# A change to a kernel

A Trainium2 kernel in raw Bass. Each change is traced through the code before it is run; then its result is given, and at the end why.

## The inputs

From the reference program:

~~~python
D_MODEL = 1024
BATCH = 1
SEQ = 256
DEPTH = 2
N_A_LAYERS = DEPTH // 2
N_B_LAYERS = DEPTH - N_A_LAYERS
NSA_HEADS = 16
NSA_HEAD_DIM = D_MODEL // NSA_HEADS
NSA_KV_GROUPS = 2
NSA_HEADS_PER_GROUP = NSA_HEADS // NSA_KV_GROUPS
NSA_KV_WIDTH = NSA_KV_GROUPS * NSA_HEAD_DIM
NSA_GATE_WIDTH = 3 * NSA_HEADS
NSA_IN_WIDTH = D_MODEL + 6 * NSA_KV_WIDTH + NSA_GATE_WIDTH
CMP_BLOCK = 32
CMP_STRIDE = 16
CMP_MLP_HIDDEN = 128
SLC_BLOCK = 64
SLC_TOPK = 16
WINDOW = 512
NSA_Q_BLOCK = 64
FORCE_BONUS = 1000.0
DIFF_HEADS = 8
DIFF_HEAD_DIM = D_MODEL // (2 * DIFF_HEADS)
DIFF_V_DIM = 2 * DIFF_HEAD_DIM
DIFF_Q_BLOCK = 128
ROPE_THETA = 500000.0
ROPE_FRACTION = 4
D_FF = 2816
DEEPNORM_ALPHA = (2 * DEPTH) ** 0.25
DEEPNORM_BETA = (8 * DEPTH) ** -0.25
NORM_EPS = 1e-5
NEG = -1e30
kernel_name = 'yoco_nsa_diffattn_macaron_deepnorm'
~~~

The reference program's inputs, by name, type and shape:

~~~text
x: float32 [1, 256, 1024]
ffn1_w_gate: float32 [2, 1024, 2816]
ffn1_w_up: float32 [2, 1024, 2816]
ffn1_w_down: float32 [2, 2816, 1024]
ffn2_w_gate: float32 [2, 1024, 2816]
ffn2_w_up: float32 [2, 1024, 2816]
ffn2_w_down: float32 [2, 2816, 1024]
ln_g: float32 [2, 3, 1024]
ln_b: float32 [2, 3, 1024]
a_w_in: float32 [1, 1024, 1840]
a_cmp_pos_k: float32 [1, 32, 64]
a_cmp_w1_k: float32 [1, 2048, 128]
a_cmp_b1_k: float32 [1, 128]
a_cmp_w2_k: float32 [1, 128, 64]
a_cmp_pos_v: float32 [1, 32, 64]
a_cmp_w1_v: float32 [1, 2048, 128]
a_cmp_b1_v: float32 [1, 128]
a_cmp_w2_v: float32 [1, 128, 64]
a_w_out: float32 [1, 1024, 1024]
b_w_kv_shared: float32 [1024, 2048]
b_w_q: float32 [1, 1024, 1024]
b_lambda_q1: float32 [1, 64]
b_lambda_k1: float32 [1, 64]
b_lambda_q2: float32 [1, 64]
b_lambda_k2: float32 [1, 64]
b_subln_g: float32 [1, 128]
b_w_out: float32 [1, 1024, 1024]
~~~

## The kernel

This version passes the check below. Parts that the changes do not touch are left out, as marked.

~~~python
from contextlib import ExitStack
import concourse.bass as bass
from concourse import mybir
F32 = mybir.dt.float32
F32R = mybir.dt.float32r
BF16 = mybir.dt.bfloat16
ALU = mybir.AluOpType
ACT = mybir.ActivationFunctionType
AX = mybir.AxisListType
P = 128
SEQ, D, FF, DEPTH = 256, 1024, 2816, 2
TOKS = SEQ // P
# ... lines 13 to 31 left out
G_FULL = FF // 512
HALF = FF - 512 * G_FULL
UNITS_GU = 4 * G_FULL + 2
UNITS_DOWN = FT // 2
UNITS_FFN = UNITS_GU + UNITS_DOWN
DOWN_GROUPS = [[0, 1, 2], [3, 4, 5, 6], [7, 8, 9, 10]]
assert HALF == 256 and DOWN_GROUPS[-1][-1] == UNITS_DOWN - 1
STAGES = ["ffn0", "nsa_in", "nsa_out", "ffn1", "kv", "ffn2", "diff_q", "diff_out", "ffn3"]
STAGE_UNITS = {"nsa_in": 8, "nsa_out": 4, "kv": 8, "diff_q": 4, "diff_out": 4}
STAGE_UNITS.update({f"ffn{i}": UNITS_FFN for i in range(4)})
NORM_OF = {"ffn0": 0, "nsa_out": 1, "ffn1": 2, "ffn2": 3, "diff_out": 4, "ffn3": 5}
def attention_jobs(heads_per_turn):
    jobs, turns = [], []
    for tok in range(TOKS):
        for share in range(2):
            h0 = share * heads_per_turn
            per_job = 2 - tok
            sets = [list(range(h, h + per_job)) for h in range(h0, h0 + heads_per_turn, per_job)]
            jobs += [(len(turns), tok, heads, heads is sets[-1]) for heads in sets]
            turns.append((tok, share))
# ... lines 52 to 58 stand in the diff
    for i in range(len(jobs) + 3):
        yield i, i < len(jobs), 0 <= i - 2 < len(jobs), i - 3
def ends_turn(jobs, j, turn):
    return j >= 0 and jobs[j][3] and jobs[j][0] == turn
def jobs_through(jobs, turn):
    return sum(job[0] <= turn for job in jobs)
def count_events():
    unit, fill, turn = {}, {}, []
    n = 0
    for stage in STAGES:
        unit[stage] = n
        n += STAGE_UNITS[stage]
    e = 1
    for stage in STAGES:
# ... lines 73 to 83 left out
    for stage in STAGES:
# ... lines 85 to 87 left out
        if stage == "nsa_in":
# ... lines 89 to 91 left out
            four("qr", "nsa", 0)
            for i, _, tr, pv in job_steps(NSA_JOBS):
                if i == 0:
                    pair("q", 1)
                if tr:
                    turn.append(("p", "nsa", i - 2))
                if i == 3:
                    turn.append(("pc",))
                if 3 <= i < 7:
                    turn.append(("qr", "nsa", 1, i - 3))
                if i == TILE0_DONE["nsa"]:
                    pair("x", "nsa_o", 0)
            pair("x", "nsa_o", 1)
        if stage == "diff_q":
            for name in ("kr", "ks"):
                for tok in range(TOKS):
                    four(name, "diff", tok)
            four("qr", "diff", 0)
            for i, _, tr, pv in job_steps(DIFF_JOBS):
                if tr:
                    turn.append(("p", "diff", i - 2))
                for part in LATE_PARTS.get(i, ()):
                    turn.append(("qr", "diff", 1, part))
                if i == TILE0_DONE["diff"]:
                    pair("x", "diff_o", 0)
            pair("x", "diff_o", 1)
        if stage in NORM_OF and stage != "ffn3":
# ... lines 119 to 122 left out
UNIT_OF, FILL_OF, TURN_OF, SPLIT_OF = count_events()
def units_through(stage, g):
    if stage.startswith("ffn"):
        in_stage = min(4 * (g + 1), UNITS_GU) if g <= G_FULL else UNITS_FFN
    else:
        in_stage = 4 * (g + 1)
    return UNIT_OF[stage] + in_stage
TILE0_FILLS = {(s, g): e // TOKS + 1 for (s, g, tok), e in FILL_OF.items() if tok == 0}
N_UNITS = UNIT_OF["ffn3"] + UNITS_FFN
def unit_shape(n):
    stage = [s for s in STAGES if UNIT_OF[s] <= n][-1]
    j = n - UNIT_OF[stage]
    if stage.startswith("ffn"):
        return (4, 512) if j < 4 * G_FULL else (8, HALF) if j < UNITS_GU else (2, D)
    if stage in ("nsa_out", "diff_out"):
# ... lines 138 to 141 left out
def build_program(nc, x_in, const, squares_in, w_gates, w_ups, w_downs, ln_g, ln_b, w_in, w_out_a, cmp_pos, cmp_w1, cmp_b1,
                  cmp_w2, w_kv, w_q, lambdas, subln_g, w_out_b, out):
    with ExitStack() as ctx:
        def sb(name, shape, dt=F32, scope=ctx):
            return scope.enter_context(nc.sbuf_tensor(name, shape, dt))
        def sem(name):
            return ctx.enter_context(nc.semaphore(name))
# ... lines 149 to 155 left out
        norm_gb = sb("norm_gb", [P, 2, D])
        probs = norm_gb[:].rearrange("p a c -> p (a c)")[:, 0:1536].rearrange("p (j c) -> p j c", j=3)
        w1k = norm_gb[:].rearrange("p a (b h) -> p (a b) h", h=HID)
# ... lines 159 to 171 left out
        mean_var = sb("mean_var", [P, TOKS, 2])
        rstd = sb("rstd", [P, TOKS, 2])
# ... lines 174 to 191 left out
        nsa = ExitStack()
        with nsa:
            kv_a = sb("kv_a", [P, TOKS, KV_COLS], scope=nsa)
            nq = sb("nq", [P, TOKS, D], scope=nsa)
            nqs = sb("nqs", [P, NSA_HEADS, SEQ], F32R, nsa)
            nks = sb("nks", [P, 2, 2, NSA_GROUPS, SEQ], F32R, nsa)
            blk = sb("blk", [P, 2, CMP_BLOCK // 2, NSA_GROUPS * N_CMP], scope=nsa)
            w1v = sb("w1v", [P, CMP_BLOCK // 2, HID], scope=nsa)
            hid = sb("hid", [P, 2, NSA_GROUPS * N_CMP], scope=nsa)
            hid_rep = sb("hid_rep", [P, NSA_GROUPS, 8, 16], scope=nsa)
            kcb = sb("kcb", [P, NSA_GROUPS, 2, 16], scope=nsa)
            vcb = sb("vcb", [P, NSA_GROUPS, 8, DH], scope=nsa)
            cs = sb("cs", [P, TOKS, NSA_HEADS, 16], scope=nsa)
            cmax = sb("cmax", [P, TOKS, NSA_HEADS], scope=nsa)
            csum = sb("csum", [P, TOKS, NSA_HEADS], scope=nsa)
            pct = sb("pct", [P, 4, P], scope=nsa)
            gate = sb("gate", [P, TOKS, 3 * NSA_HEADS], scope=nsa)
# ... lines 209 to 235 left out
        hi_ready = sem("hi_ready")
        lo_ready = sem("lo_ready")
        unit_used = sem("unit_used")
        tile0_full = sem("tile0_full")
        half_full = sem("half_full")
        half_ready = sem("half_ready")
        acc_free = sem("acc_free")
        silu_done = sem("silu_done")
        tr_full = sem("tr_full")
        tr_hi = sem("tr_hi")
        tr_free = [sem(f"tr_free{bank}") for bank in range(2)]
        beside_hi = sem("beside_hi")
        beside_ready = sem("beside_ready")
        k_dup = sem("k_dup")
# ... lines 250 to 255 stand in the diff
        hid_ready = sem("hid_ready")
        cmp_full = sem("cmp_full")
        cmp_ready = sem("cmp_ready")
        cs_full = sem("cs_full")
        cs_shifted = sem("cs_shifted")
        cs_copied = sem("cs_copied")
        cexp_done = sem("cexp_done")
        gate_exp = sem("gate_exp")
        score_full = sem("score_full")
        max_ready = sem("max_ready")
        exp_done = sem("exp_done")
        turn_full = sem("turn_full")
        turn_read = sem("turn_read")
# ... lines 269 to 295 left out
        def _(sp):
# ... lines 297 to 300 left out
            def load(n, src, freed=None):
                if freed is not None:
                    sp.wait_ge(lo_ready, freed)
                elif n >= SLOTS:
                    sp.wait_ge(lo_ready, n - SLOTS + 1)
                sp.dma_start(weights(raw, n), src).then_inc(raw_in[n % SLOTS], 16)
            def load_ffn(stage):
                i = int(stage[3])
                n0 = UNIT_OF[stage]
# ... lines 310 to 322 left out
                for j in range(UNITS_DOWN):
                    load(n0 + UNITS_GU + j, rows(wd, 2 * P * j, 2, 0, D))
            def load_columns(stage, w, chunks):
                n = UNIT_OF[stage]
# ... lines 327 to 330 left out
            def load_rows(stage, w):
                for j in range(KT // 2):
                    load(UNIT_OF[stage] + j, rows(w, 2 * P * j, 2, 0, D))
            load_ffn("ffn0")
            load_columns("nsa_in", w_in, [(D, 512), (D + 512, KV_COLS - 512), (0, 512), (512, 512)])
            load_rows("nsa_out", w_out_a)
# ... lines 337 to 340 left out
            load_rows("diff_out", w_out_b)
            load_ffn("ffn3")
            sp.wait_ge(x_ready, 2 * len(NORM_OF) - 1)
# ... lines 344 to 350 left out
        def _(pool):
            step = [0]
            def link(ins):
                step[0] += 1
                ins.then_inc(pool_step, 1)
                pool.wait_ge(pool_step, step[0])
# ... lines 357 to 359 left out
                             (w2_sb[:], cmp_w2.rearrange("b h d -> h b d")),
                             (lam_in[:], lambdas.partition_broadcast(P)), (sub_g[:], subln_g.partition_broadcast(P))):
                pool.dma_start(dst, src).then_inc(small_in, 16)
            def load_norm(k):
                if k:
                    pool.wait_ge(x_ready, 2 * k)
                if k in (1, 4):
                    kind, jobs = ("nsa", NSA_JOBS) if k == 1 else ("diff", DIFF_JOBS)
                    pool.wait_ge(tr_full, TURN_OF["p", kind, len(jobs) - 1] + 1)
                for j, w in enumerate((ln_g, ln_b)):
                    pool.dma_start(norm_gb[:, j, :], w[k].partition_broadcast(P)).then_inc(norm_in, 16)
            def inverse_root(k):
                for tok in range(TOKS):
                    pool.wait_ge(stats_ready, 2 * k + tok + 1)
# ... lines 374 to 379 stand in the diff
                link(pool.tensor_tensor(a, r, bc(cos2[:, tok:tok + 1, :], P, heads, ROT), ALU.mult))
                link(pool.tensor_tensor(b, r, bc(sin2[:, tok:tok + 1, :], P, heads, ROT), ALU.mult))
                link(pool.tensor_tensor(v[:, :, 0:h], a[:, :, 0:h], b[:, :, h:ROT], ALU.subtract))
                return pool.tensor_tensor(v[:, :, h:ROT], b[:, :, 0:h], a[:, :, h:ROT], ALU.add)
            def split_units(n0, n1):
                for n in range(n0, n1):
                    slot, (k, c) = n % SLOTS, unit_shape(n)
                    pool.wait_ge(raw_in[slot], 16 * (n // SLOTS + 1))
                    pool.wait_ge(unit_used, n - SLOTS + 1)
                    hi = w_hi[:, slot, 0:k * c]
                    pool.tensor_copy(hi, raw[:, slot, 0:k * c]).then_inc(hi_ready, 1)
                    pool.wait_ge(hi_ready, n + 1)
                    pool.tensor_tensor(w_lo[:, slot, 0:k * c], raw[:, slot, 0:k * c], hi.bitcast(F32),
                                       ALU.subtract).then_inc(lo_ready, 1)
            def heads_of(v, tok, c0, heads):
                return v[:, tok, c0:c0 + heads * DH].rearrange("p (h d) -> p h d", d=DH)
            link(pool.memset(half_pow[:], -0.5))
# ... lines 397 to 399 left out
            pool.wait_ge(x_ready, 2)
            pool.dma_start(w1k, cmp_w1[0].rearrange("(l p) h -> p l h", p=P)).then_inc(w1_in, 16)
            pool.dma_start(w1v[:], cmp_w1[1].rearrange("(l p) h -> p l h", p=P)).then_inc(w1_in, 16)
            for tok in range(TOKS):
# ... lines 404 to 409 left out
                link(rotate(heads_of(kv_a, tok, KS, 2), tok, 2))
# ... lines 411 to 419 left out
            split_units(UNIT_OF["nsa_out"], UNIT_OF["nsa_out"] + 4)
            load_norm(1)
            inverse_root(1)
            load_norm(2)
            inverse_root(2)
            for tok in range(TOKS):
                pool.wait_ge(acc_free, FILL_OF["kv", 0, tok] + 1)
                if tok:
                    pool.wait_ge(rope_done, 5)
                rotate(heads_of(k_nat, tok, 0, 16), tok, 16).then_inc(rope_done, 1)
            load_norm(3)
            inverse_root(3)
            for tok in range(TOKS):
                pool.wait_ge(acc_free, FILL_OF["diff_q", 0, tok] + 1)
# ... lines 434 to 443 stand in the diff
            load_norm(5)
            inverse_root(5)
        @block.scalar
        def _(act):
            def split_unit(n, slot, in_count, used):
                act.wait_ge(raw_in[slot], in_count)
                if used is not None:
                    act.wait_ge(unit_used, used)
                k, c = unit_shape(n)
                act.activation(w_hi[:, slot, 0:k * c], raw[:, slot, 0:k * c], ACT.Copy).then_inc(hi_ready, 1)
            def split_units(n0, n1):
                for n in range(n0, min(n1, N_UNITS)):
                    split_unit(n, n % SLOTS, 16 * (n // SLOTS + 1), n - SLOTS + 1 if n >= SLOTS else None)
            def high_part(name, dst):
                act.wait_ge(tr_full, TURN_OF[name] + 1)
                act.activation(dst, trb[:, TURN_OF[name] % 2].rearrange("p (k c) -> p k c", c=P), ACT.Copy).then_inc(
                    tr_hi, 1)
            def copy_turned(name, dst):
                t = TURN_OF[name]
                act.wait_ge(tr_full, t + 1)
                act.activation(dst, trb[:, t % 2].rearrange("p (k c) -> p k c", c=P), ACT.Copy).then_inc(
                    tr_free[t % 2], 1)
            def copy_heads(name, tok, part, dst):
                copy_turned((*name, tok, part), dst[:, 4 * part:4 * part + 4, tok * P:(tok + 1) * P])
            def split_beside(k):
                act.wait_ge(rope_done, k + 1)
                dst, src = beside[k][:, :, 0, :], rotated[k]
                if len(src.shape) == 4:
                    for m in range(2):
                        ins = act.activation(dst[:, 2 * m:2 * m + 2], src[:, m], ACT.Copy)
# ... lines 474 to 479 stand in the diff
            def ffn_stage(stage, pending):
                n0, e0, t0 = UNIT_OF[stage], FILL_OF[stage, 0, 0], TURN_OF["h", stage, 0, 0]
                pending()
                def silu(tok, c):
                    act.activation(sil[:, tok, 0:c], acc[:, 2 * tok, 0:c], ACT.Silu).then_inc(silu_done, 1)
                def h_high(t, bank, g, tok, k):
                    act.wait_ge(tr_full, t + 1)
                    act.activation(ht_hi[:, bass.ds(4 * g, k), tok * P:(tok + 1) * P],
                                   trb[:, bank, 0:k * P].rearrange("p (k c) -> p k c", c=P),
                                   ACT.Copy).then_inc(tr_hi, 1)
                with act.Fori(0, G_FULL - 1) as g:
                    act.wait_ge(tile0_full, g + TILE0_FILLS[stage, 0])
                    silu(0, 512)
# ... lines 493 to 498 left out
                    h_high(2 * g + t0, t0 % 2, g, 0, 4)
                    h_high(2 * g + (t0 + 1), (t0 + 1) % 2, g, 1, 4)
                for g in (G_FULL - 1, G_FULL):
                    c = 512 if g < G_FULL else HALF
                    filled(act, stage, g, 0)
                    silu(0, c)
                    n = n0 + 4 * (g + 1)
                    split_units(n, n + c // 128 - 1)
                    if g == G_FULL:
                        h_high(t0 + 2 * g, t0 % 2, g, 0, c // P)
                    filled(act, stage, g, 1)
                    silu(1, c)
                    split_units(n + c // 128 - 1, n + c // 128)
# ... lines 512 to 518 stand in the diff
            def exps(kind, jobs, i, base):
                turn, tok, heads, _ = jobs[i]
                width = P * (tok + 1)
                act.wait_ge(max_ready, base + i + 1)
                if i >= 3:
                    act.wait_ge(tr_full, TURN_OF["p", kind, i - 3] + 1)
                k = 0
                for h in heads:
                    for m in range(2):
                        ins = act.activation(probs[:, i % 3, k * width:(k + 1) * width],
                                             score_bank[i % 3][:, k * width:(k + 1) * width], ACT.Exp,
                                             bias=neg_max[:, i % 3, k:k + 1],
                                             accum_out=sums[:, tok, m, h:h + 1])
                        k += 1
# ... lines 533 to 536 left out
            split_units(0, 4)
            ffn_stage("ffn0", lambda: x_high("start", 1))
            n0 = UNIT_OF["nsa_in"]
            x_high("ffn0", 1)
            split_units(n0 + 4, n0 + 8)
# ... lines 542 to 554 left out
            for tok in range(TOKS):
                ins = act.activation(gate[:, tok, :], kv_a[:, tok, GT:GT + 48], ACT.Exp, scale=-1.0)
            ins.then_inc(gate_exp, 1)
            for part in range(4):
                copy_heads(("qr", "nsa"), 0, part, nqs)
# ... lines 560 to 562 left out
            compressed_exp(0)
            for i, sc, tr, pv in job_steps(NSA_JOBS):
                if tr:
                    copy_p("nsa", i - 2, npt)
                if i == 3:
                    copy_turned(("pc",), pct[:])
                if 3 <= i < 7:
                    copy_heads(("qr", "nsa"), 1, i - 3, nqs)
                if sc:
                    exps("nsa", NSA_JOBS, i, 0)
                if i == 1:
                    compressed_exp(1)
                    split_beside(3)
                if i == TILE0_DONE["nsa"]:
# ... lines 577 to 583 stand in the diff
            n0 = UNIT_OF["kv"]
            x_high("ffn1", 1)
            split_units(n0 + 4, n0 + 12)
            ffn_stage("ffn2", lambda: None)
            n0 = UNIT_OF["diff_q"]
            x_high("ffn2", 1)
            for k in range(4, 6):
                split_beside(k)
            act.wait_ge(lam_sum, 1)
            act.activation(lam[:, 0:2], lam[:, 0:2], ACT.Exp).then_inc(lam_exp, 1)
            for part in (0, 2):
                copy_heads(("kr", "diff"), 0, part, dks[:, 0])
            split_beside(6)
            for part in (0, 2):
                copy_heads(("kr", "diff"), 1, part, dks[:, 0])
            for tok in range(TOKS):
                for part in (0, 2):
                    copy_heads(("ks", "diff"), tok, part, dks[:, 1])
            for part in (0, 2):
                copy_heads(("qr", "diff"), 0, part, dqs)
            split_beside(7)
            for i, sc, tr, pv in job_steps(DIFF_JOBS):
                if tr:
                    copy_p("diff", i - 2, dpt)
                for part in LATE_PARTS.get(i, ()):
# ... lines 609 to 622 stand in the diff
        @block.vector
        def _(dve):
            step = [0]
            def link(ins):
                step[0] += 1
                ins.then_inc(dve_step, 1)
                dve.wait_ge(dve_step, step[0])
            def split_unit(n, slot, ready):
                dve.wait_ge(hi_ready, ready)
                k, c = unit_shape(n)
                dve.tensor_tensor(w_lo[:, slot, 0:k * c], raw[:, slot, 0:k * c],
                                  w_hi[:, slot, 0:k * c].bitcast(F32), ALU.subtract).then_inc(lo_ready, 1)
            def split_units(n0, n1):
                for n in range(n0, min(n1, N_UNITS)):
                    split_unit(n, n % SLOTS, n + 1)
            def low_part(name, hi, lo):
                t = TURN_OF[name]
                dve.wait_ge(tr_hi, SPLIT_OF[name] + 1)
                dve.tensor_tensor(lo, trb[:, t % 2].rearrange("p (k c) -> p k c", c=P), hi.bitcast(F32),
                                  ALU.subtract).then_inc(tr_free[t % 2], 1)
# ... lines 643 to 646 left out
            def split_beside(k):
                dve.wait_ge(beside_hi, k + 1)
                hi, lo, src = beside[k][:, :, 0, :], beside[k][:, :, 1, :], rotated[k]
                if len(src.shape) == 4:
                    for m in range(2):
                        ins = dve.tensor_tensor(lo[:, 2 * m:2 * m + 2], src[:, m],
                                                hi[:, 2 * m:2 * m + 2].bitcast(F32), ALU.subtract)
                else:
                    ins = dve.tensor_tensor(lo, src, hi.bitcast(F32), ALU.subtract)
# ... lines 656 to 658 left out
                dve.wait_ge(tr_full, t + 1)
                dve.tensor_copy(dst, trb[:, t % 2].rearrange("p (k c) -> p k c", k=k)).then_inc(tr_free[t % 2], 1)
            def norm(stage, tok):
                k = NORM_OF[stage]
                group = G_FULL + 1 if stage.startswith("ffn") else 0
                e = FILL_OF[stage, group, tok]
                filled(dve, stage, group, tok)
                dve.scalar_tensor_tensor(y[:, tok, :], x[:, tok, :], ALPHA,
                                         acc[:, 2 * tok:2 * tok + 2].rearrange("p a c -> p (a c)"),
                                         ALU.mult, ALU.add).then_inc(acc_free, 1)
                dve.wait_ge(acc_free, e + 1)
                for half in range(2):
                    ins = dve.bn_stats(stats[:, tok, half, :], y[:, tok, half * 512:(half + 1) * 512])
                link(ins)
# ... lines 673 to 681 stand in the diff
                n0, e0, s0 = UNIT_OF[stage], FILL_OF[stage, 0, 0], SPLIT_OF["h", stage, 0, 0]
                t0 = TURN_OF["h", stage, 0, 0]
                i0 = 2 * (G_FULL + 1) * int(stage[3])
                pending()
                def gated(i, tok, c):
                    dve.wait_ge(silu_done, i + 1)
                    dve.scalar_tensor_tensor(h_nat[:, tok, 0:c], sil[:, tok, 0:c], 0.5, acc[:, 2 * tok + 1, 0:c],
                                             ALU.mult, ALU.mult).then_inc(acc_free, 1)
                def h_low(s, bank, g, tok, k):
                    dve.wait_ge(tr_hi, s + 1)
                    dve.tensor_tensor(ht_lo[:, bass.ds(4 * g, k), tok * P:(tok + 1) * P],
                                      trb[:, bank, 0:k * P].rearrange("p (k c) -> p k c", c=P),
                                      ht_hi[:, bass.ds(4 * g, k), tok * P:(tok + 1) * P].bitcast(F32),
                                      ALU.subtract).then_inc(tr_free[bank], 1)
# ... lines 696 to 704 left out
                for g in (G_FULL - 1, G_FULL):
# ... lines 706 to 708 left out
                    split_units(n, n + c // 128 - 1)
# ... lines 710 to 712 left out
                    split_units(n + c // 128 - 1, n + c // 128)
# ... lines 714 to 716 left out
                split_units(n0 + UNITS_GU + 4, n0 + UNITS_FFN)
                norm(stage, 0)
                split_units(n0 + UNITS_FFN, n0 + UNITS_FFN + 2)
                if stage != "ffn3":
                    x_low(stage, 0)
                split_units(n0 + UNITS_FFN + 2, n0 + UNITS_FFN + 3)
# ... lines 723 to 726 left out
                split_units(n0 + UNITS_FFN + 3, n0 + UNITS_FFN + 4)
            def last_norm():
                tok, k, e = 1, NORM_OF["ffn3"], FILL_OF["ffn3", G_FULL + 1, 1]
                halves = [slice(half * 512, (half + 1) * 512) for half in range(2)]
                for half, cols in enumerate(halves):
# ... lines 732 to 735 left out
                    ins = dve.scalar_tensor_tensor(y[:, tok, cols], x[:, tok, cols], ALPHA, acc[:, 2 * tok + half],
                                                   ALU.mult, ALU.add)
                    link(ins)
                    ins = dve.bn_stats(stats[:, tok, half, :], y[:, tok, cols])
                link(ins)
                dve.bn_aggr(mean_var[:, tok, :], stats[:, tok].rearrange("p a b -> p (a b)")).then_inc(stats_ready, 1)
                dve.wait_ge(stats_ready, 2 * k + tok + 1)
                dve.wait_ge(norm_in, 32 * (k + 1))
                for cols in halves:
                    ins = dve.scalar_tensor_tensor(y[:, tok, cols], y[:, tok, cols], mean_var[:, tok, 0:1],
                                                   norm_gb[:, 0, cols], ALU.subtract, ALU.mult)
                link(ins)
                dve.wait_ge(rstd_ready, 2 * k + tok + 1)
                for cols in halves:
                    dve.scalar_tensor_tensor(x[:, tok, cols], y[:, tok, cols], rstd[:, tok, 1:2], norm_gb[:, 1, cols],
                                             ALU.mult, ALU.add).then_inc(half_ready, 1)
            def out_stage(stage):
                n = UNIT_OF[stage] + 4
                norm(stage, 0)
                split_units(n, n + 2)
                x_low(stage, 0)
                split_units(n + 2, n + 3)
                norm(stage, 1)
                split_units(n + 3, n + 4)
# ... lines 760 to 772 left out
            split_units(0, 4)
            ffn_stage("ffn0", lambda: x_low("start", 1))
            n0 = UNIT_OF["nsa_in"]
# ... lines 776 to 781 left out
            link(dve.memset(kcb[:], 0.0))
            for tok in range(TOKS):
# ... lines 784 to 786 left out
                split_units(n0 + 4 + 2 * tok, n0 + 6 + 2 * tok)
            for k in range(2):
                split_beside(k)
            for b in range(2):
                t = TURN_OF["kc", b]
                dve.wait_ge(tr_full, t + 1)
                for g in range(NSA_GROUPS):
                    for r in range(2):
                        rr = slice(r * DH, (r + 1) * DH)
                        lanes = trb[rr, t % 2, g * SEQ:(g + 1) * SEQ].rearrange("p (c l r) -> p c l r", l=8, r=2)
                        for a in range(2):
                            ins = dve.tensor_tensor(
                                blk[rr, b, 8 * a:8 * a + 8, g * N_CMP:(g + 1) * N_CMP],
                                lanes[:, a:a + N_CMP, :, r].rearrange("p c l -> p l c"),
                                bc(pos_sb[rr, b, 8 * a:8 * a + 8].unsqueeze(2), DH, 8, N_CMP), ALU.add)
                ins.then_inc(tr_free[t % 2], 1)
            def queries_out(tok):
                filled(dve, "nsa_in", 1, tok)
                dve.tensor_scalar(nq[:, tok, :], acc[:, 2 * tok:2 * tok + 2].rearrange("p a c -> p (a c)"),
                                  DH ** -0.5, None, ALU.mult).then_inc(acc_free, 1)
# ... lines 807 to 824 left out
            for g in range(NSA_GROUPS):
                ins = dve.tensor_tensor(vcb[:, g], bc(aux[:, 1, 64 + g * DH:64 + (g + 1) * DH].unsqueeze(1), P, 8, DH),
                                        bc(heads8, P, 8, DH), ALU.mult)
# ... lines 828 to 831 left out
            link(dve.tensor_scalar(gates, gates, 1.0, None, ALU.add))
            dve.reciprocal(gates, gates)
            queries_out(1)
            def compressed_shift(tok):
                dve.wait_ge(cs_full, tok + 1)
                dve.tensor_tensor(cs[:, tok], aux[:, tok, 0:256].rearrange("p (h c) -> p h c", c=16),
                                  bc(cmp_mask[:, tok:tok + 1, :], P, NSA_HEADS, 16), ALU.add).then_inc(cs_copied, 1)
                dve.wait_ge(cs_copied, tok + 1)
                link(dve.tensor_reduce(cmax[:, tok, :], cs[:, tok], AX.X, ALU.max))
                dve.tensor_tensor(cs[:, tok], cs[:, tok], bc(cmax[:, tok, :].unsqueeze(2), P, NSA_HEADS, 16),
                                  ALU.subtract).then_inc(cs_shifted, 1)
            def compressed_share(tok):
                dve.wait_ge(cexp_done, tok + 1)
                link(dve.tensor_reduce(csum[:, tok, :], cs[:, tok], AX.X, ALU.add))
                link(dve.reciprocal(csum[:, tok, :], csum[:, tok, :]))
                link(dve.scalar_tensor_tensor(csum[:, tok, :], csum[:, tok, :], cst[:, C_ANY + tok:C_ANY + tok + 1],
                                              gate[:, tok, 0:NSA_HEADS], ALU.mult, ALU.mult))
            def nsa_mix(turn):
# ... lines 850 to 853 left out
                link(dve.reciprocal(share[:, :, 0:8], sums[:, tok, :, heads]))
                link(dve.tensor_tensor(share[:, :, 0:8], share[:, :, 0:8],
                                       gate[:, tok, NSA_HEADS:].rearrange("p (m h) -> p m h", m=2)[:, :, heads],
                                       ALU.mult))
# ... lines 858 to 861 left out
                for to, (bank, f) in zip(dst, parts):
                    ins = dve.tensor_tensor(to, bank.rearrange("p (h d) -> p h d", d=DH),
                                            bc(f.unsqueeze(2), P, 8, DH), ALU.mult)
                ins.then_inc(turn_read, 1)
                dve.wait_ge(turn_read, turn + 1)
                link(dve.tensor_tensor(o, o, dst[1], ALU.add))
                dve.tensor_tensor(o, o, dst[2], ALU.add).then_inc(turn_mixed, 1)
            compressed_shift(0)
            for i, sc, tr, pv in job_steps(NSA_JOBS):
# ... lines 871 to 882 left out
                if i == TILE0_DONE["nsa"]:
                    x_low("nsa_o", 0)
            x_low("nsa_o", 1)
            out_stage("nsa_out")
            ffn_stage("ffn1", lambda: x_low("nsa_out", 1))
            n0 = UNIT_OF["kv"]
            x_low("ffn1", 1)
            for tok in range(TOKS):
# ... lines 891 to 893 left out
                split_units(n0 + 4 + 2 * tok, n0 + 6 + 2 * tok)
            for tok in range(TOKS):
# ... lines 896 to 898 left out
                split_units(n0 + 8 + 2 * tok, n0 + 10 + 2 * tok)
            ffn_stage("ffn2", lambda: None)
            n0 = UNIT_OF["diff_q"]
            x_low("ffn2", 1)
            link(dve.tensor_tensor(lam_pr, lam_in[:, 0:4:2, :], lam_in[:, 1:4:2, :], ALU.mult))
            dve.tensor_reduce(lam[:, 0:2], lam_pr, AX.X, ALU.add).then_inc(lam_sum, 1)
            for k in range(4, 6):
                split_beside(k)
            def diff_queries_out(tok):
                filled(dve, "diff_q", 0, tok)
                dve.wait_ge(beside_ready, 5 + tok)
                dve.tensor_scalar(dq[:, tok, :], acc[:, 2 * tok:2 * tok + 2].rearrange("p a c -> p (a c)"),
                                  DH ** -0.5, None, ALU.mult).then_inc(acc_free, 1)
            diff_queries_out(0)
            dve.wait_ge(lam_exp, 1)
            link(dve.tensor_tensor(lam[:, 2:3], lam[:, 0:1], lam[:, 1:2], ALU.subtract))
            dve.tensor_scalar(lam[:, 3:4], lam[:, 2:3], LAMBDA_INIT, None, ALU.add)
            def copy_heads(name, tok, part, dst):
                copy_turned((name, "diff", tok, part), dst[:, 4 * part:4 * part + 4, tok * P:(tok + 1) * P])
# ... lines 918 to 927 left out
            for part in (1, 3):
                copy_heads("qr", 0, part, dqs)
            split_beside(7)
            def diff_read(turn):
# ... lines 932 to 934 left out
                link(dve.reciprocal(share[:, :, 0:4], sums[:, tok, :, heads]))
                link(dve.tensor_scalar(share[:, 1, 0:4], share[:, 1, 0:4], lam[:, 3:4], None, ALU.mult))
                dve.wait_ge(turn_full, len(NSA_TURNS) + turn + 1)
                for m, dst in enumerate(diff_parts(turn)):
                    ins = dve.tensor_tensor(dst, acc[:, 2 + m].rearrange("p (h d) -> p h d", d=DIFF_V),
                                            bc(share[:, m, 0:4].unsqueeze(2), P, 4, DIFF_V), ALU.mult)
# ... lines 941 to 943 left out
                return [v.rearrange("p (h d) -> p h d", d=DIFF_V)
                        for v in (dq[:, tok, g * 512:(g + 1) * 512], branch[0])]
            def diff_subtract(turn):
                o, t = diff_parts(turn)
                dve.wait_ge(turn_read, len(NSA_TURNS) + turn + 1)
                link(dve.tensor_tensor(o, o, t, ALU.subtract))
                link(dve.tensor_tensor(t, o, o, ALU.mult))
                link(dve.tensor_reduce(rms[:, 0, turn, :], t, AX.X, ALU.add))
                dve.tensor_scalar(rms[:, 0, turn, :], rms[:, 0, turn, :], 1.0 / DIFF_V, EPS, ALU.mult, ALU.add).then_inc(
                    rms_ready, 1)
            def diff_norm(turn):
                o, _ = diff_parts(turn)
                dve.wait_ge(rms_pow, turn + 1)
                link(dve.tensor_tensor(o, o, bc(rms[:, 1, turn, :].unsqueeze(2), P, 4, DIFF_V), ALU.mult))
# ... lines 958 to 964 stand in the diff
                for turn in range(last):
                    if ends_turn(DIFF_JOBS, pv - 1, turn):
                        diff_subtract(turn)
                    if ends_turn(DIFF_JOBS, pv - NORM_LAG[turn], turn):
# ... lines 969 to 981 stand in the diff
        @block.tensor
        def _(pe):
            def three(out_ap, s_hi, s_lo, hi, lo, first, last):
                pe.matmul(out_ap, s_hi, hi, start=first, stop=False)
                pe.matmul(out_ap, s_hi, lo, start=False, stop=False)
                return pe.matmul(out_ap, s_lo, hi, start=False, stop=last)
            def columns_unit(n, j, tok):
                hi, lo = weights(w_hi, n), weights(w_lo, n)
                cols = hi.shape[2]
                for k in range(4):
                    kt = 4 * (j % 2) + k
                    ins = three(acc[:, 2 * tok + j // 2, 0:cols], xt_hi[:, kt, tok * P:(tok + 1) * P],
                                xt_lo[:, kt, tok * P:(tok + 1) * P], hi[:, k, :], lo[:, k, :], kt == 0, kt == KT - 1)
# ... lines 995 to 1014 left out
            def run_units(tok, n0, js, emit, ready=None, between=None):
                for pos, j in enumerate(js):
# ... lines 1017 to 1019 left out
                    if tok == 0:
                        pe.wait_ge(lo_ready, n + 1 if ready is None else ready + pos)
# ... lines 1022 to 1037 left out
            def turn_x(stage, tok):
                pe.wait_ge(x_ready, 2 * NORM_OF[stage] + tok + 1)
                turn_wide(("x", stage, tok), x[:, tok, :])
            def copied(*name):
                t = TURN_OF[name]
                pe.wait_ge(tr_free[t % 2], t // 2 + 1)
# ... lines 1044 to 1049 left out
            def group(tok, e, n0, js, emit, between=None, operand=None):
                open_acc(e)
                if operand is not None:
                    for part in range(2):
                        copied(*operand, part)
                finish(tok, run_units(tok, n0, js, emit, between=between))
            def ffn_stage(stage, turn_rest, operand, next_x):
                n0, e0, t0 = UNIT_OF[stage], FILL_OF[stage, 0, 0], TURN_OF["h", stage, 0, 0]
# ... lines 1058 to 1062 left out
                for part in range(2):
                    copied(*operand, 1, part)
# ... lines 1065 to 1084 left out
                for i, js in enumerate(DOWN_GROUPS):
                    if i == len(DOWN_GROUPS) - 1:
                        for tok in range(TOKS):
                            copied("h", stage, G_FULL, tok)
                    ins = run_units(0, n0 + UNITS_GU, js, emit, between={
# ... lines 1090 to 1095 left out
                    if stage == "ffn3" and i == len(DOWN_GROUPS) - 1:
                        for half in range(2):
                            for j in js:
                                ins = emit(n0 + UNITS_GU + j, j, 1, [half])
# ... lines 1100 to 1104 left out
                    ins = run_units(1, n0 + UNITS_GU, js, emit, between={
# ... lines 1106 to 1108 left out
            def out_stage(stage, o_name):
                n0, e = UNIT_OF[stage], FILL_OF[stage, 0, 0]
                emit = rows_unit(xt_hi, xt_lo, KT)
                turns = len(NSA_TURNS) if stage == "nsa_out" else len(NSA_TURNS) + len(DIFF_TURNS)
                jobs = len(NSA_JOBS) if stage == "nsa_out" else len(NSA_JOBS) + len(DIFF_JOBS)
                src = nq if stage == "nsa_out" else dq
# ... lines 1115 to 1138 left out
            def values(kind, jobs, j, base, pt_sb, v_of, width, first, per_turn):
# ... lines 1140 to 1142 left out
                copied("p", kind, j)
# ... lines 1144 to 1162 left out
            n0 = UNIT_OF["nsa_in"]
# ... lines 1164 to 1171 left out
            def swap_halves(name, of, src):
                t = TURN_OF[name]
                copied(*of)
                pe.wait_ge(tr_free[t % 2], t // 2)
                pe.matmul(trb[:, t % 2], swap, src, start=True, stop=True).then_inc(tr_full, 1)
            def hidden(b):
                copied("kc", b)
# ... lines 1179 to 1200 left out
            def compressed_scores(tok):
                for part in range(2):
                    copied("q", tok, part)
# ... lines 1204 to 1217 left out
                               for m in range(2)]})
            compressed_scores(0)
            for part in range(4):
                turn_heads(("qr", "nsa"), 0, part, 2)
            def nsa_first(turn_no):
                tok, g = NSA_TURNS[turn_no]
                if turn_no:
                    pe.wait_ge(turn_read, turn_no)
                else:
                    pe.wait_ge(cs_copied, 2)
                    copied("pc")
                pe.matmul(aux[:, 1], pct[:, 2 * tok + g, :], vcb[:, g].rearrange("p h d -> p (h d)"), start=True,
                          stop=True)
# ... lines 1231 to 1239 stand in the diff
                if i == 2:
                    pe.wait_ge(cs_copied, 1)
                if sc:
                    scores(NSA_JOBS, i, 0, lambda h, m: nqs[:, h], lambda h, m, part: nks[:, part, m, h // 8])
                if i == 0:
                    turn_q(1)
                if i == 1:
                    compressed_scores(1)
                if tr:
                    turn_p("nsa", i - 2, 0)
                if i == 3:
                    pe.wait_ge(cexp_done, 2)
                    turn(("pc",), [cs[:, tok, 8 * g:8 * g + 8].rearrange("p h c -> p (h c)")
                                   for tok in range(TOKS) for g in range(NSA_GROUPS)])
                if 3 <= i < 7:
                    turn_heads(("qr", "nsa"), 1, i - 3, 3)
                if pv >= 0:
                    values("nsa", NSA_JOBS, pv, 0, npt,
                           lambda h, m, kb: kv_a[:, kb, (VS, VW)[m] + (h // 8) * DH:(VS, VW)[m] + (h // 8 + 1) * DH],
                           DH, nsa_first, 8)
                if i == TILE0_DONE["nsa"]:
                    pe.wait_ge(turn_mixed, 2)
                    turn_wide(("x", "nsa_o", 0), nq[:, 0, :])
            out_stage("nsa_out", "nsa_o")
            ffn_stage("ffn1", lambda: turn_x("nsa_out", 1), ("x", "nsa_out"), True)
            n0, e = UNIT_OF["kv"], FILL_OF["kv", 0, 0]
# ... lines 1266 to 1270 left out
            n0, e = UNIT_OF["diff_q"], FILL_OF["diff_q", 0, 0]
            def swap_keys(parts):
                for tok, part in parts:
                    swap_halves(("ks", "diff", tok, part), ("kr", "diff", tok, part),
                                dks[:, 0, 4 * part:4 * part + 4, tok * P:(tok + 1) * P])
            parts = [(tok, part) for tok in range(TOKS) for part in range(4)]
            group(0, e, n0, range(4), columns_unit,
                  {3: lambda: turn_x("ffn2", 1)}, ("x", "ffn2", 0))
            group(1, e + 1, n0, range(4), columns_unit,
                  {1: lambda: [turn_heads(("kr", "diff"), tok, part, 4 + tok) for tok, part in parts[:4]],
                   2: lambda: [turn_heads(("kr", "diff"), tok, part, 4 + tok) for tok, part in parts[4:]],
                   3: lambda: swap_keys(parts[:4])}, ("x", "ffn2", 1))
            swap_keys(parts[4:])
            for part in range(4):
                turn_heads(("qr", "diff"), 0, part, 6)
            pe.wait_ge(acc_free, e + 1)
            base = len(NSA_JOBS)
            def diff_first(turn_no):
# ... lines 1289 to 1297 stand in the diff
                if sc:
                    scores(DIFF_JOBS, i, base, lambda h, m: dqs[:, 8 * m + h],
                           lambda h, m, part: dks[:, part, 8 * m + h])
                if tr:
                    turn_p("diff", i - 2, base)
                for part in LATE_PARTS.get(i, ()):
                    turn_heads(("qr", "diff"), 1, part, 7)
                if pv >= 0:
                    values("diff", DIFF_JOBS, pv, base, dpt,
                           lambda h, m, kb: v_b[:, kb, h * DIFF_V:(h + 1) * DIFF_V], DIFF_V, diff_first, 4)
                if i == TILE0_DONE["diff"]:
                    pe.wait_ge(turn_mixed, len(NSA_TURNS) + 2)
                    turn_wide(("x", "diff_o", 0), dq[:, 0, :])
            out_stage("diff_out", "diff_o")
            ffn_stage("ffn3", lambda: turn_x("diff_out", 1), ("x", "diff_out"), False)
# ... lines 1313 to 1320 left out
    for tok in range(TOKS):
# ... lines 1322 to 1368 left out
~~~

## The check

Each version is built for the chip and then run in the instruction-level simulator with its race detector on. The run must end, and the outputs must be finite and agree with the reference within bounds. A version can fail by a data race, a semaphore race, a deadlock, NaN or inf, wrong values, a read of memory that it has not written, or a refusal by the build. The simulator fills memory that was never written with NaN and refuses most reads of bytes that still belong to an earlier tile.

## Change 1, to the kernel above

~~~diff
--- before.py
+++ after.py
@@ -52,7 +52,7 @@
     return jobs, turns
 NSA_JOBS, NSA_TURNS = attention_jobs(NSA_HEADS // 2)
 DIFF_JOBS, DIFF_TURNS = attention_jobs(DIFF_HEADS // 2)
-DIFF_POOL_UNITS, DIFF_UNIT_STEPS = 2, (12, 13)
+LAST_UNIT_STEP = 12
 TILE0_DONE = {"nsa": 14, "diff": 9}
 LATE_PARTS = {2: (0, 1), 3: (2, 3)}
 def job_steps(jobs):
@@ -250,6 +250,8 @@
         x_ready = sem("x_ready")
         stats_ready = sem("stats_ready")
         rstd_ready = sem("rstd_ready")
+        centred = sem("centred")
+        scaled = sem("scaled")
         masks_ready = sem("masks_ready")
         rope_done = sem("rope_done")
         hid_full = sem("hid_full")
@@ -374,6 +376,9 @@
                     link(pool.tensor_scalar(rstd[:, tok, 0:1], mean_var[:, tok, 1:2], EPS, None, ALU.add))
                     pool.tensor_tensor(rstd[:, tok, 1:2], rstd[:, tok, 0:1], half_pow[:, 0:1],
                                        ALU.pow).then_inc(rstd_ready, 1)
+                    if tok == 0:
+                        pool.wait_ge(scaled, k + 1)
+                        pool.tensor_tensor(x[:, 0, :], y[:, 0, :], norm_gb[:, 1, :], ALU.add).then_inc(x_ready, 1)
             def rotate(v, tok, heads):
                 a, b = rope_a[:, 0:heads], rope_b[:, 0:heads]
                 r, h = v[:, :, 0:ROT], ROT // 2
@@ -434,10 +439,12 @@
                 if tok:
                     pool.wait_ge(rope_done, 7)
                 rotate(heads_of(dq, tok, 0, 16), tok, 16).then_inc(rope_done, 1)
-            split_units(UNIT_OF["diff_out"], UNIT_OF["diff_out"] + DIFF_POOL_UNITS)
+            split_units(UNIT_OF["diff_out"], UNIT_OF["diff_out"] + 2)
             for k in range(len(DIFF_TURNS)):
                 pool.wait_ge(rms_ready, k + 1)
                 pool.tensor_tensor(rms[:, 1, k, :], rms[:, 0, k, :], half_pow[:], ALU.pow).then_inc(rms_pow, 1)
+                if k == 1:
+                    split_units(UNIT_OF["diff_out"] + 2, UNIT_OF["diff_out"] + 3)
                 if k == len(DIFF_TURNS) - 2:
                     load_norm(4)
             inverse_root(4)
@@ -474,6 +481,11 @@
                 else:
                     ins = act.activation(dst, src, ACT.Copy)
                 ins.then_inc(beside_hi, 1)
+            def scale(stage):
+                k = NORM_OF[stage]
+                act.wait_ge(centred, k + 1)
+                act.wait_ge(rstd_ready, 2 * k + 1)
+                act.activation(y[:, 0, :], y[:, 0, :], ACT.Copy, scale=rstd[:, 0, 1:2]).then_inc(scaled, 1)
             def x_high(of, tok):
                 for part in range(2):
                     high_part(("x", of, tok, part), xt_hi[:, 4 * part:4 * part + 4, tok * P:(tok + 1) * P])
@@ -512,7 +524,9 @@
                     for tok in range(TOKS):
                         if tok or g < G_FULL:
                             h_high(t0 + 2 * g + tok, (t0 + tok) % 2, g, tok, c // P)
-                split_units(n0 + UNITS_GU + 4, n0 + UNITS_FFN + 2)
+                split_units(n0 + UNITS_GU + 4, n0 + UNITS_FFN + 1)
+                scale(stage)
+                split_units(n0 + UNITS_FFN + 1, n0 + UNITS_FFN + 2)
                 if stage != "ffn3":
                     x_high(stage, 0)
                 split_units(n0 + UNITS_FFN + 2, n0 + UNITS_FFN + 4)
@@ -577,7 +591,9 @@
                     x_high("nsa_o", 0)
             x_high("nsa_o", 1)
             n0 = UNIT_OF["nsa_out"]
-            split_units(n0 + 4, n0 + 6)
+            split_units(n0 + 4, n0 + 5)
+            scale("nsa_out")
+            split_units(n0 + 5, n0 + 6)
             x_high("nsa_out", 0)
             split_units(n0 + 6, n0 + 8)
             ffn_stage("ffn1", lambda: x_high("nsa_out", 1))
@@ -609,14 +625,15 @@
                     copy_heads(("qr", "diff"), 1, part, dqs)
                 if sc:
                     exps("diff", DIFF_JOBS, i, len(NSA_JOBS))
-                if i in DIFF_UNIT_STEPS:
-                    k = DIFF_POOL_UNITS + DIFF_UNIT_STEPS.index(i)
-                    split_units(n0 + 4 + k, n0 + 5 + k)
+                if i == LAST_UNIT_STEP:
+                    split_units(n0 + 7, n0 + 8)
                 if i == TILE0_DONE["diff"]:
                     x_high("diff_o", 0)
             x_high("diff_o", 1)
             n0 = UNIT_OF["diff_out"]
-            split_units(n0 + 4, n0 + 6)
+            split_units(n0 + 4, n0 + 5)
+            scale("diff_out")
+            split_units(n0 + 5, n0 + 6)
             x_high("diff_out", 0)
             split_units(n0 + 6, n0 + 8)
             ffn_stage("ffn3", lambda: x_high("diff_out", 1))
@@ -673,9 +690,14 @@
                 dve.bn_aggr(mean_var[:, tok, :], stats[:, tok].rearrange("p a b -> p (a b)")).then_inc(stats_ready, 1)
                 dve.wait_ge(stats_ready, 2 * k + tok + 1)
                 dve.wait_ge(norm_in, 32 * (k + 1))
-                link(dve.scalar_tensor_tensor(y[:, tok, :], y[:, tok, :], mean_var[:, tok, 0:1], norm_gb[:, 0, :],
-                                              ALU.subtract, ALU.mult))
+                ins = dve.scalar_tensor_tensor(y[:, tok, :], y[:, tok, :], mean_var[:, tok, 0:1], norm_gb[:, 0, :],
+                                               ALU.subtract, ALU.mult)
+                if tok == 0:
+                    ins.then_inc(centred, 1)
+                    return
+                link(ins)
                 dve.wait_ge(rstd_ready, 2 * k + tok + 1)
+                dve.wait_ge(x_ready, 2 * k + 1)
                 dve.scalar_tensor_tensor(x[:, tok, :], y[:, tok, :], rstd[:, tok, 1:2], norm_gb[:, 1, :],
                                          ALU.mult, ALU.add).then_inc(x_ready, 1)
             def ffn_stage(stage, pending):
@@ -958,7 +980,7 @@
                 dve.scalar_tensor_tensor(o, o, 1.0 - LAMBDA_INIT, bc(sub_g[:].unsqueeze(1), P, 4, DIFF_V),
                                          ALU.mult, ALU.mult).then_inc(turn_mixed, 1)
             last = len(DIFF_TURNS) - 1
-            NORM_LAG = (4, 2, 2)
+            NORM_LAG = (3, 2, 2)
             for i, sc, tr, pv in job_steps(DIFF_JOBS):
                 if sc:
                     maxima(DIFF_JOBS, i, len(NSA_JOBS))
@@ -969,13 +991,11 @@
                         diff_norm(turn)
                 if pv >= 0 and DIFF_JOBS[pv][3]:
                     diff_read(DIFF_JOBS[pv][0])
-                if i - 1 in DIFF_UNIT_STEPS:
-                    k = DIFF_POOL_UNITS + DIFF_UNIT_STEPS.index(i - 1)
-                    split_units(n0 + 4 + k, n0 + 5 + k)
                 if i == TILE0_DONE["diff"]:
                     x_low("diff_o", 0)
             diff_subtract(last)
             diff_norm(last)
+            split_units(n0 + 7, n0 + 8)
             x_low("diff_o", 1)
             out_stage("diff_out")
             ffn_stage("ffn3", lambda: x_low("diff_out", 1))
@@ -1231,9 +1251,11 @@
             pe.wait_ge(masks_ready, 2)
             pe.wait_ge(acc_free, e + 3)
             for i, sc, tr, pv in job_steps(NSA_JOBS):
-                if i in (0, 8):
+                if i < 8 and i % 2 == 0:
+                    copied("qr", "nsa", 0, i // 2)
+                if i == 8:
                     for part in range(4):
-                        copied("qr", "nsa", i // 8, part)
+                        copied("qr", "nsa", 1, part)
                 if i == 0:
                     for m in range(2):
                         copied("ks", m)
@@ -1289,9 +1311,12 @@
                 if turn_no:
                     pe.wait_ge(turn_read, len(NSA_TURNS) + turn_no)
             for i, sc, tr, pv in job_steps(DIFF_JOBS):
-                if i in (0, 4):
+                if i in (0, 2):
+                    for m in range(2):
+                        copied("qr", "diff", 0, 2 * m + i // 2)
+                if i == 4:
                     for part in range(4):
-                        copied("qr", "diff", i // 4, part)
+                        copied("qr", "diff", 1, part)
                 if i == 0:
                     for tok, part in parts:
                         copied("ks", "diff", tok, part)
~~~

### Trace

1. Hunks, in order.
 - Constants: `DIFF_POOL_UNITS`/`DIFF_UNIT_STEPS` become `LAST_UNIT_STEP = 12`.
 - Semaphores: `centred` and `scaled` are new.
 - `inverse_root`: for tok 0, Pool waits `scaled`, adds `norm_gb[:, 1]` to `y[:, 0]`, writes `x[:, 0]` and increments `x_ready`.
 - Pool, diff: units 0 and 1 of diff_out are split first; unit 2 is split after pow k==1.
 - Act: new `scale` on `y[:, 0]`, placed after one next-stage unit in `ffn_stage`, nsa_out and diff_out.
 - Act, diff loop: at i==12 only unit 3 (`n0 + 7`) is split.
 - DVE `norm`: tok 0 stops at `centred`; tok 1 gains a wait on `x_ready`.
 - DVE, diff: `NORM_LAG` goes from (4,2,2) to (3,2,2); the low part of unit 3 moves after `diff_norm(last)`.
 - PE: the waits for `qr` tok 0 are spread over steps, for nsa and diff.

2. Does `x_ready` keep a single order? Norm k needs Pool to bring it to 2k+1 and, for every norm before ffn3's, DVE to bring it to 2k+2. DVE's tok-1 write sits behind `dve.wait_ge(x_ready, 2 * k + 1)`, so its increment follows Pool's. For ffn3, k=5 gives 11, the value in `sp.wait_ge(x_ready, 2 * len(NORM_OF) - 1)`. The order holds.

3. Are `y[:, 0]` and `norm_gb[:, 1]` ordered for the new readers? DVE waits `norm_in` 32(k+1), writes y and increments `centred`. Act waits `centred` k+1 and `rstd_ready` 2k+1, writes y and increments `scaled`. Pool waits `scaled` k+1. `load_norm(k+1)` waits `x_ready` 2(k+1), after both tokens. DVE's read of the old `x[:, 0]` precedes `acc_free` e+1, on which it waits before continuing to `centred`. This chain is closed.

4. Operands of the new instructions. Act takes a [128,1] SBUF scale, which the Trainium skill's ScalarE page allows as a per-partition pointer operand. Pool's add has SBUF operands only, which suits an engine with no PSUM access. No rule is broken there.

5. Can `scale` deadlock behind Act's preceding unit split? At the end of an ffn, Act splits unit `n0+UNITS_FFN`, needing `unit_used` n-SLOTS+1, and then scales. PE's `turn_x(stage, 0)` waits for `x_ready`, which now depends on that split. The step at which PE turns x within the tok-1 group is in the omitted lines around 1106, and SLOTS is also unseen. No cycle can be shown from the printed lines.

6. PE waits for `qr`. NSA tok-0 job i takes heads 2i and 2i+1; part i//2 is waited at i=0,2,4,6. Job 2 needs heads 4 and 5, part 1, waited at i=2; job 7 needs heads 14 and 15, part 3, waited at i=6. Diff tok-0 jobs take two heads with index 8m+h: jobs 0 and 1 use parts 0 and 2, jobs 2 and 3 use parts 1 and 3. The new wait is `2 * m + i // 2`, giving 0,2 and then 1,3. All operands are covered.

7. Diff schedule. `attention_jobs(4)` gives tok 0 two jobs per share and tok 1 four: 12 jobs, with turns ending at jobs 1, 3, 7 and 11. Steps run i=0..14 with pv=i-3.
 - `diff_subtract`: turn 0 at pv=2 (i=5), turn 1 at pv=4 (i=7), turn 2 at pv=8 (i=11), turn 3 after the loop.
 - `diff_norm`: turn 0 at pv=4 (i=7), turn 1 at pv=5 (i=8), turn 2 at pv=9 (i=12), turn 3 after the loop.
 `rms_ready` 1 from i=5 suffices for `diff_norm(0)` at i=7, so the shorter lag causes no cycle.

8. Who increments `hi_ready` for diff_out? Let N be unit 2's index. Pool executes `tensor_copy(...).then_inc(hi_ready, 1)` and then `pool.wait_ge(hi_ready, N + 1)`. Act, at i=12, executes the split of N+1 with its own `.then_inc(hi_ready, 1)`. With units 0 and 1 finished the count is N. Whichever engine increments first brings it to N+1, so Pool's wait is sound only if Act's increment is ordered after Pool's.

9. Is there such an order? Pool performs unit 2 after incrementing `rms_pow` to 2. Hence a wait for `rms_pow` 2 does not cover the split. The next printed Pool event is `rms_pow` 3, after `rms_ready` 3. DVE sends that at i=11 and waits for the answer in `diff_norm(2)` at i=12.

10. What does Act wait for before unit N+1 at i=12? `sc` is false (12 is not below 12), so no `exps` runs there. `copy_p("diff", 10, dpt)` needs PE's turn of probabilities 10; its body and `turn_p` are omitted, but its input is job 10's exponentials from Act itself. The bank for turn 10 is freed by a copy of an earlier turn, so DVE progress through i=11 at most is involved. PE's last explicit gate on DVE there is `turn_read` for turn 2, produced by `diff_read(2)` at i=10. The turn of `diff_o` 0 at i=9 needs `turn_mixed` +2, from `diff_norm(1)`, which knows only `rms_pow` 2. None of these shows Pool's unit 2 done.

11. Do the guards inside `split_unit` help? Act waits `raw_in[slot]`, whose load waits `lo_ready` n-SLOTS+1, and `unit_used` n-SLOTS+1. For unit N+1 the load gate is N+2-SLOTS. Only SLOTS=1 would make that gate include unit N's low part, and `raw_in[n % SLOTS]` with units split four ahead rules that out. Act never waits on `hi_ready`. No order is supplied.

12. Was the removed arrangement different? Earlier, Pool did units 0 and 1 before its first `rms_pow`. DVE's `diff_norm(0)` waited for that at i=8, and its subsequent `maxima` released Act's `exps` through `max_ready`. Act alone then did units 2 and 3. Moving unit 2 behind `rms_pow` 2 drops this chain.

13. Consequence. If Pool is slow (its copy plus a two-input subtract on 2048 elements), Act's increment for N+1 can make `hi_ready` N+1 while Pool's copy is still running. Pool would then subtract with an unfinished `w_hi`. The Trainium skill's GPSIMD page says consecutive Pool instructions are no barrier between cores, so the wait matters. DVE's low part of unit 3 waits N+2 after `rms_pow` 4 and is safe.

14. Weighing. The norm pipeline and PE waits close. The unordered pair is Pool's `hi_ready` increment and wait for diff_out unit 2 against Act's increment for unit 3. A detector working from ordering edges would report it as a semaphore race even where timing is favourable; a data race is only its consequence. The remaining doubt is the omitted `copy_p`, `turn_p` and `maxima`, and the x-turn position of step 5. The forecast is a semaphore race.

Verdict before the run: it fails with a semaphore race (chance of passing: 24 in 100).

### Result

The version failed with a semaphore race.

~~~text
SemaphoreRace: Activation (I-1442) increments semaphore 111:hi_ready from 126 to 127 and is not ordered after Pool (I-580)'s wait for it >= 126, which can be met by Pool (I-578) (incremented it to 126) and also by this update: on hardware the wait may pass after either.
~~~

## Trying a fix

Steps 8 to 11 found this fault: 126 and 127 are the `hi_ready` counts of diff_out units 2 (Pool) and 3 (Activation). Activation must learn that Pool's split is over before its own; waiting for `lo_ready` 126 also orders the low parts.

~~~diff
--- before.py
+++ after.py
@@ -627,4 +627,5 @@
                     exps("diff", DIFF_JOBS, i, len(NSA_JOBS))
                 if i == LAST_UNIT_STEP:
+                    act.wait_ge(lo_ready, n0 + 7)
                     split_units(n0 + 7, n0 + 8)
                 if i == TILE0_DONE["diff"]:
~~~

Pool brings `lo_ready` to 126 only after its wait on `hi_ready`, so Activation's increment to 127 now follows that wait. Nothing Pool needs for unit 2 comes from Activation after step 12: `rms_ready` 2 is sent at step 7, so a cycle is unlikely. DVE raises `lo_ready` to 127 only after Activation's increment. The remaining risk is a second fault in the `x_ready` pipeline or left-out lines, which the first report may have hidden. Chance of passing: 82 in 100.

The patched version passed the check.

The run confirms that the added wait removes the reported race and that no deadlock or hidden `x_ready` fault follows in the simulator; the patched version was not run on a chip. The patch cures the fault with slightly more order than needed: Activation now also waits for Pool's subtract. A wait on `hi_ready` for `n0 + 7` at the same place would order it after Pool's copy, which by the rule is enough against the reported race; that form was not run.

## Why change 1 failed

Where every increment adds 1, as on `hi_ready` here, an increment that a wait for at least a count does not include must come after that wait, or after the increments that it counted; ordered after neither, it can meet the wait in their place. Before the change, Pool's units preceded its first `rms_pow`, so Act was ordered behind them by the chain of step 12.

Harm on a chip is unclear. The wait could really pass early, but copy and subtract both start at partition 0, so each core reads only its own partitions. The GPSIMD page warns about partitions that a different core wrote, and it has each core start an instruction once it has finished its own share of the one before.

The trace in hindsight. The forecast before the run was right. Steps 8 to 10 decided it: two engines incrementing `hi_ready`, and no path from Pool's unit 2 to Act at i=12. Step 12 names correctly what protected the earlier kernel.

Step 13 quotes the page rightly that consecutive Pool instructions are no barrier between cores, but its "so the wait matters" does not follow: that warning covers partitions written by a different core, while here each core subtracts on the partitions that it copied itself. For the same reason its sentence that Pool would subtract with an unfinished `w_hi` is not shown.

Step 10 rested partly on the omitted `copy_p`, `turn_p` and `maxima`, and step 11 on an unseen `SLOTS`; the message confirms their conclusion. Step 5's open deadlock doubt is settled for the simulator, since the patched version keeps `scale` where it was.

To carry over. When part of a job counted on a shared semaphore moves later on one engine, check that every other engine's next increment is ordered after the first engine's wait or after the increments that this wait counts, not just after an earlier event of that engine such as `rms_pow` 2.
